# A change to a kernel

A Trainium2 kernel in raw Bass. Each change is traced through the code before it is run; then its result is given, and at the end why.

## The inputs

From the reference program:

~~~python
D_MODEL = 1024
BATCH = 1
SEQ = 512
DEPTH = 1
GDN_HEADS = 4
GDN_HEAD_DIM = 128
GDN_WIDTH = GDN_HEADS * GDN_HEAD_DIM
GDN_CONV = 4
GDN_CHUNK = 64
DIL_HEADS = 8
DIL_HEAD_DIM = 64
DIL_WIDTH = DIL_HEADS * DIL_HEAD_DIM
DIL_PATTERNS = ((128, 1), (512, 4), (2048, 16))
BAND_BLOCK = 128
MIX_WIDTH = GDN_WIDTH + DIL_WIDTH
IN_COLS = 3 * GDN_WIDTH + GDN_WIDTH + 2 * GDN_HEADS + 3 * DIL_WIDTH
D_FF = 2816
FFN_CONV = 3
EPS = 1e-6
DEPTH_2 = 2
GRID_W = 64
CTX_LEN = 256
EXPAND = 2
D_INNER = EXPAND * D_MODEL
HG_HEAD_DIM = 128
HG_HEADS = D_INNER // HG_HEAD_DIM
HG_STREAMS = 5
FT_GROUPS = 8
FT_GROUP_DIM = D_INNER // FT_GROUPS
CHUNK = 64
N_MIXERS = 2
N_HGRN = (DEPTH_2 + 1) // 2
N_FOURIER = DEPTH_2 // 2
_drawn_inputs = setup_inputs
def setup_inputs(seed=0):
    out = dict(first_inputs(seed))
    for name, value in second_inputs(seed + 1).items():
        if name != "x":
            out[name + "_2"] = value
    return out
def setup_inputs(seed=0):
    import zlib
    import numpy as np
    out = dict(_drawn_inputs(seed))
    spreads = {}
    factors = {'norm1_w': 3.5,
     'gdn_norm_w': 6.387,
     'norm2_w': 4.152,
     'final_norm_w': 2.822,
     'ctx_2': 8.0,
     'c_ctx_2': 8.0,
     'ada_b_2': 5.586,
     'norm_g_2': 3.419,
     'hg_lb_logits_2': 6.839,
     'hg_norm_g_2': 6.336}
    for name, (base, spread) in spreads.items():
        noise = np.random.default_rng([zlib.crc32(name.encode()), seed]).standard_normal(out[name].shape)
        drawn = base * np.exp(spread * noise) if base else spread * noise
        out[name] = __import__('jax').numpy.asarray(drawn.astype(out[name].dtype))
    for name, factor in factors.items():
        out[name] = (out[name] * factor).astype(out[name].dtype)
    return out
~~~

## The kernel

This version passes the check below. Parts that the changes do not touch are left out, as marked.

~~~python
from contextlib import ExitStack
import numpy as np
import concourse.bass as bass
from concourse import mybir
F32 = mybir.dt.float32
F32R = mybir.dt.float32r
U32 = mybir.dt.uint32
ALU = mybir.AluOpType
ACT = mybir.ActivationFunctionType
AX = mybir.AxisListType
P = 128
T = 512
TT = T // P
D = 1024
KT = D // P
# ... lines 16 to 26 left out
NST, NSPLIT, NLIN = 4, 3, 3
# ... lines 28 to 31 left out
ROWS = {}
_at = 0
for _name, _n in [("norm1", 8), ("norm2", 8), ("final1", 8), ("conv", 48), ("gdn_norm", 1),
# ... lines 35 to 77 left out
def make_units():
    units, tiles = [], []
    def add(w, rows, col, x, start=True, stop=True, ctx=False, back=0):
# ... lines 81 to 85 left out
    raws = [dict(w="ada_w", layer=l, rows=(4 * kh, 4), col=j * 2 * P, lin=False, raw=(l * BLOCKS + j) * 2 + kh)
            for l in range(2) for j in range(BLOCKS) for kh in range(2)]
    late = raws[32:]
    for t in range(28):
        add("w_in", (0, 8), t * P if t < 16 else O_B + (t - 16) * P, "h")
    units.extend(raws[:32])
    for n in range(KT):
        add("w_out", (0, 8), n * P, "g")
    for r in ROUND:
        for j in r:
            for half in range(2):
                add("w_up", (0, 8), half * FF + j * P, "h")
        for n in range(KT):
            add("w_down", (r[0], len(r)), n * P, "g")
    for hd in range(HG):
        for s in range(5):
            add("hg_w_in", (0, 8), s * E_IN + hd * P, "h", ctx=s in (1, 2, 3))
    for n in range(EARLY):
        add("hg_w_out", (0, 8), n * P, "h", stop=False)
    units.extend(late)
    for n in range(EARLY):
        add("hg_w_out", (8, 8), n * P, "g", start=False, back=EARLY - 1 - n)
    for n in range(EARLY, KT):
        add("hg_w_out", (0, 8), n * P, "h", stop=False)
        add("hg_w_out", (8, 8), n * P, "g", start=False)
    for half in range(2):
        for gi in range(4 * half, 4 * half + 4):
            for part in range(2):
                for c in range(2):
                    add("ft_w_in", (0, 8), part * E_IN + (2 * gi + c) * P, "f" if part == 0 else "h")
        for n in range(KT):
            add("ft_w_out", (8 * half, 8), n * P, "g")
# ... lines 118 to 125 left out
def view(ap, dims, off=0):
    return bass.AP(tensor=ap.tensor, offset=ap.offset + off, ap=[list(ap.ap[0])] + [list(x) for x in dims])
def build(nc, d, out, upto=99, debug=None):
# ... lines 129 to 132 left out
    with ctx:
        sems = {}
        def S(name):
            if name not in sems:
                sems[name] = ctx.enter_context(nc.semaphore("s_" + name))
            return sems[name]
# ... lines 139 to 155 left out
        ones = at("ones", 122, [P, P])
        sq = at("sq", 122.5, [P, 2, T])
        hf = at("hf", 126.5, [P, 2, T])
# ... lines 159 to 162 left out
        qkv = at("qkv", A0 + 8, [P, 12, T])
# ... lines 164 to 166 left out
        bqkv = at("bqkv", A0 + 32, [P, 12, T])
        raw = at("raw", A0 + 56, [P, 2, T + 8])
# ... lines 169 to 176 left out
        w8 = at("w8", A0 + 70.75, [P, KT, 8])
        w8h = at("w8h", A0 + 72.25, [P, KT, 8], F32R)
        w8l = at("w8l", A0 + 72.5, [P, KT, 8], F32R)
# ... lines 180 to 215 left out
        vcT = sq
        ctok = hf
        st2 = rs
        rsy = hf
# ... lines 220 to 231 left out
        fh = at("fh", A0 + 42, [P, KT, T], F32R)
        fl = at("fl", A0 + 58, [P, KT, T], F32R)
        otok = at("otok", A0 + 42, [P, TT, D])
        xg = at("xg", A0 + 58, [P, KT, T])
        rscol = small[:, 240:244]
        sscol, r1col = small[:, 244:248], small[:, 192:196]
        bank = [ctx.enter_context(nc.psum_tensor(f"bank{i}", [P, 512], F32)) for i in range(8)]
        mcol = bank[7][:, 2 * P:2 * P + 96]
# ... lines 240 to 245 stand in the diff
        eps2 = small[:, 3:4]
        pick = small[:, 1:3]
        ada = small[:, 32:128]
        lb, oml = small[:, 128:160], small[:, 160:192]
        acoef = small[:, 192:240]
        beta, ggc, gcc, egc, kec = (gs[:, 16 * i:16 * i + 16] for i in range(5))
        ab = gs[:, 80:96]
        t1, t2 = gs[:, 96:128], gs[:, 128:160]
        nmx, den, rden = gs[:, 192:224], gs[:, 224:256], gs[:, 256:288]
        block = ctx.enter_context(nc.Block())
        def raw_view(u):
            return view(stage[:, u["slot"], 0, 0:1], [[2 * P, 4], [1, 2 * P]])
        def tile_last(t):
            return tiles[t][-1]
# ... lines 260 to 268 left out
        late_units = [u for u in units if not u["lin"] and u["raw"] >= 32]
        raw_last = {u["raw"] // 2: u for u in units if not u["lin"]}
# ... lines 271 to 290 left out
        def _(sp):
# ... lines 292 to 316 left out
            sp.dma_start(w8[:], d["w_in"][0, :, O_BA:O_BA + 8].rearrange("(k p) c -> p k c", p=P)).then_inc(S("cst_in"), 16)
# ... lines 318 to 345 left out
            def settle(self, back=0):
                name, value = self.past[-1 - back]
                self.eng.wait_ge(S(name), value)
        def evac_name(t):
            return f"evac{t % NLIN}"
        @block.tensor
        def _(pe):
            pos = [0]
            def unit(u, first_x=None, between=iter(()), ks=None, slots=(1, 5)):
                slot, nk = u["slot"], u["rows"][1]
                if not u["lin"]:
                    j, kh = u["raw"] // 2, u["raw"] % 2
                    if u["raw"] == 0:
                        pe.wait_ge(S("silc_ready"), 2)
                    vec = silp_late if u["raw"] >= 32 else silp
                    if u["raw"] == 32:
# ... lines 362 to 375 left out
                if u["start"] and t >= NLIN:
                    pe.wait_ge(S(evac_name(t)), t // NLIN)
                s = l % NSPLIT
                ks = ks or list(range(nk))
                for k in ks:
# ... lines 381 to 385 left out
                    pe.matmul(bank[t % NLIN][:], wh[:, s, k, :], xh[:, k, :], start=a, stop=False)
                    pe.matmul(bank[t % NLIN][:], wh[:, s, k, :], xl[:, k, :], start=False, stop=False)
                    mm = pe.matmul(bank[t % NLIN][:], wl[:, s, k, :], xh[:, k, :], start=False, stop=b)
                    if k in slots:
                        next(between, None)
                if u["ctx"]:
                    next(between, None)
# ... lines 393 to 404 left out
                mm.then_inc(S("unit_done"), 1)
# ... lines 406 to 412 left out
            def whole_tile(t):
# ... lines 414 to 417 left out
                pe.wait_ge(S(evac_name(t)), t // NLIN)
                for k in range(KT):
                    pe.wait_ge(S("x_whole"), KT * WHOLE[t] + k + 1)
                    mm = pe.matmul(bank[t % NLIN][:], stage[:, u["slot"], k, :], whole(k), start=(k == 0), stop=(k == KT - 1))
                    mm.then_inc(S("whole_mm" if k < KT - 1 else "unit_done"), 1)
            def units_to(tile, first_x=None, between=iter(())):
                while True:
                    u = units[pos[0]]
                    unit(u, first_x, between)
# ... lines 427 to 430 left out
            def two_tiles(t, name, base, tail):
# ... lines 432 to 436 left out
                def product(u, k):
                    w, o = u["lin_no"] % NSPLIT, bank[u["tile"] % NLIN]
# ... lines 439 to 441 left out
                    if k == nk - 1:
                        mm.then_inc(S("unit_done"), 1)
                for i, u in enumerate(pair):
                    pe.wait_ge(S(f"stage_free{u['slot']}"), u["load"] + 1)
                    if u["start"]:
                        pe.wait_ge(S(evac_name(u["tile"])), u["tile"] // NLIN)
# ... lines 448 to 455 left out
            def sum_of(m, part, width=T, b=3, buf=sq):
# ... lines 457 to 460 left out
                pe.matmul(bank[b][:, 0:width], ones[:], buf[:, part, 0:width], start=(part == 0), stop=(part == 1)
                          ).then_inc(S("sq_used"), 1)
            def double_sum():
                for part in range(2):
                    for b, c, buf in ((4, epsones, sq), (4, ones, facc)):
                        if part == 0:
                            pe.wait_ge(S("sq_add"), SQ_ADDS[3] + 12)
                        else:
                            pe.wait_ge(S("sq_ready"), KT * 2 + 2 * KT - (buf is sq))
                        pe.matmul(bank[b][:], c[:], buf[:, part, :], start=(part == 0 and buf is sq), stop=(part == 1 and buf is facc)
                                  ).then_inc(S("sq_used"), 1)
                for part in range(2):
# ... lines 473 to 481 stand in the diff
                if k == 0:
                    pe.wait_ge(S(f"stage_free{u['slot']}"), u["load"] + 1)
                pe.wait_ge(S("h_ready"), k + 1)
                pe.matmul(bank[0][:], wh[:, 0, k, :], hh[:, k, :], start=(k == 0), stop=False)
                pe.matmul(bank[0][:], wh[:, 0, k, :], hl[:, k, :], start=False, stop=False)
                mm = pe.matmul(bank[0][:], wl[:, 0, k, :], hh[:, k, :], start=False, stop=(k == KT - 1))
                if k == KT - 1:
                    mm.then_inc(S("unit_done"), 1)
# ... lines 490 to 509 left out
                first_products(k)
            def turn_raw(k):
                if k >= 2:
                    pe.wait_ge(S("xT_ev"), k - 1)
                for a in range(TT):
                    mm = pe.transpose(bank[4 + k % 2][:, a * P:(a + 1) * P], xtok[:, a, k * P:(k + 1) * P], ident[:])
                mm.then_inc(S("xT_ps"), 1)
            for t in range(28):
                if t:
# ... lines 519 to 540 stand in the diff
                if a == 0:
                    for t in (25, 26, 27):
                        pe.wait_ge(S(evac_name(t)), t // NLIN + 1)
                elif a >= 2:
                    pe.wait_ge(S("vb_ev"), a - 1)
                for j in range(4):
                    mm = pe.transpose(bank[1 + a % 2][:, j * P:(j + 1) * P], bqkv[:, 8 + j, a * P:(a + 1) * P], ident[:])
                mm.then_inc(S("vb_T"), 1)
            def scores(n):
# ... lines 550 to 553 left out
                pe.matmul(bank[0][:, 0:(i + 1) * P], bqkv[o:o + 64, h // 2, i * P:(i + 1) * P],
                          bqkv[o:o + 64, 4 + h // 2, 0:(i + 1) * P], start=True, stop=True).then_inc(S("s_done"), 1)
# ... lines 556 to 565 left out
            def weigh(hp):
# ... lines 567 to 569 left out
                for j in range(TT):
                    for i in range(2):
                        o = 64 * i
                        mm = pe.matmul(bank[2][o:o + 64, j * P:T], bqkv[:, 8 + hp, j * P + o:j * P + o + 64],
# ... lines 574 to 588 left out
            for c in range(TT):
# ... lines 590 to 592 left out
                for h in range(4):
                    mm = pe.matmul(bank[3][:, h * P:(h + 1) * P], ones[:], G["ug"][:, h, :], start=True, stop=True)
# ... lines 595 to 598 left out
                else:
                    pe.wait_ge(S("l2_rs"), 8)
                    pe.wait_ge(S("l2_done"), 8)
                for h in range(4):
                    pe.matmul(bank[4][:, h * P:(h + 1) * P], qkv[:, 4 + h, tok], qkv[:, 4 + h, tok], start=True, stop=True)
                for h in range(4):
                    pe.matmul(bank[5][:, h * P:(h + 1) * P], qkv[:, 4 + h, tok], qkv[:, h, tok], start=True, stop=True)
                for h in range(4):
                    mm = pe.transpose(bank[6][:, h * P:(h + 1) * P], qkv[:, 8 + h, tok], ident[:])
# ... lines 608 to 610 left out
                for h in range(4):
                    mm = pe.transpose(bank[3][:, h * P:(h + 1) * P], qkv[:, 4 + h, tok], ident[:])
# ... lines 613 to 684 left out
            for h in range(4):
                pe.wait_ge(S("l2_sq"), 9 + h)
                pe.matmul(bank[3 + h][:], ones[:], head_square(h), start=True, stop=True).then_inc(S("l2_sum"), 1)
            first = units[pos[0]:pos[0] + 2]
            pe.wait_ge(S("ob_lo"), 4)
            for u in first:
                assert u["w"] == "w_out"
                w, o = u["lin_no"] % NSPLIT, bank[u["tile"] % NLIN]
                pe.wait_ge(S(f"stage_free{u['slot']}"), u["load"] + 1)
                pe.wait_ge(S(evac_name(u["tile"])), u["tile"] // NLIN)
# ... lines 695 to 698 left out
            for k in range(4):
                pe.wait_ge(S("oa_lo"), k + 1)
                for u in first:
                    w, o = u["lin_no"] % NSPLIT, bank[u["tile"] % NLIN]
# ... lines 703 to 705 left out
                    if k == 3:
                        mm.then_inc(S("unit_done"), 1)
# ... lines 708 to 739 left out
            def turn_values(h):
                tv = T_HG + 5 * h + 3
                pe.wait_ge(S(evac_name(tv)), tv // NLIN + 1)
# ... lines 743 to 816 left out
            def meansq(h):
# ... lines 818 to 820 left out
                pe.matmul(bank[3][:], ones[:], vcT[:, 1, :], start=True, stop=True).then_inc(S("ms_mm"), 1)
# ... lines 822 to 890 left out
            def turn_x(k):
                pe.wait_ge(S(evac_name(T_HO + k)), (T_HO + k) // NLIN + 1)
# ... lines 893 to 910 left out
            for a in range(TT):
                mm = pe.matmul(bank[7][:, a:a + 1], rs[0:1, a * P:(a + 1) * P], ones[0:1, 0:1], start=True, stop=True)
# ... lines 913 to 931 left out
            for gi in range(GROUPS):
# ... lines 933 to 935 left out
                for g in range(2):
                    if g == 0:
                        pe.wait_ge(S(evac_name(t + 1)), (t + 1) // NLIN + 1)
# ... lines 939 to 961 left out
            for a in range(TT):
                for part in range(2):
                    mm = pe.matmul(bank[3][:, a:a + 1], sq[:, part, a * P:(a + 1) * P], ones[:, 0:1], start=(part == 0), stop=(part == 1))
# ... lines 965 to 967 left out
        def _(act):
            do = Own(act, "act_chain")
            A = nc.scalar
            def high(l):
# ... lines 972 to 975 left out
                if l >= NSPLIT:
                    act.wait_ge(S("unit_done"), l - NSPLIT + 1)
# ... lines 978 to 983 left out
            def finish_tile(t):
                highs_behind(t)
                act.wait_ge(S("unit_done"), tile_last(t) + 1)
            def evac(t, ins):
                do(ins, evac_name(t), t // NLIN + 1)
            def square_of(m, n, src, name, value, width=T):
                if n < 2 and m > 1:
                    act.wait_ge(S("sq_used"), SQ_SUMS[m])
                elif n < 2:
                    act.wait_ge(S("l2_sum"), 12)
# ... lines 994 to 996 left out
                do(A.activation(sq[:, n % 2, 0:width], src, ACT.Square), "sq_ready")
                if m == 3:
                    if n == 0:
                        act.wait_ge(S("flo"), FT)
                    do(A.activation(facc[:, n % 2, :], src, ACT.Square, scale=vcol("final1", n)), "sq_ready")
            def root(dst, src, width=T, value=None, bias=halfeps):
                do(A.activation(small[:, 252:253], halfeps, ACT.Ln))
                act.wait_ge(S("sq_used"), value)
                do(A.activation(dst[:, 0:width], src[:, 0:width], ACT.Ln, scale=1.0 / D, bias=bias))
                do.settle()
                do(A.activation(dst[:, 0:width], dst[:, 0:width], ACT.Exp, scale=-0.5), "rs_ready")
            def split_high(m, dst, width=T, shift=None, k=None):
                for k in range(KT) if k is None else [k]:
                    act.wait_ge(S("hf_ready"), KT * HF[m] + k + 1)
                    if shift:
                        do(A.activation(dst[:, k, :], hf[:, k % 2, 0:width], ACT.Identity, bias=shift(k)), "hh_ready")
                    else:
                        do(A.activation(dst[:, k, :], hf[:, k % 2, 0:width], ACT.Copy), "hh_ready")
            def residual_tiles(t0, m):
                for n in range(KT):
# ... lines 1017 to 1036 stand in the diff
                if j >= 2:
                    act.wait_ge(S("mod_mm"), j - 1)
                do(A.activation((modrow if j < 16 else modrow_late)[:, j % 2, :], bank[7][:, 0:2 * P], ACT.Copy), "mod_ev")
            def rows_in(name, src):
                r0, n = ROWS[name]
                done = 0
                while done < n:
                    a = r0 + done
                    k = min(n - done, P - a % P)
                    act.dma_start(rowsT[a % P:a % P + k, a // P, :], src[done:done + k, :]).then_inc(S("rows_in"), 16)
# ... lines 1047 to 1052 left out
            rows_in("conv", d["conv_qkv_w"].rearrange("a i (k p) -> (a i k) p", p=P))
# ... lines 1054 to 1066 left out
            do(A.activation(small[:, 252:253], halfeps, ACT.Ln))
            act.wait_ge(S("ss_ready"), TT)
            do(A.activation(r1col, sscol, ACT.Ln, scale=1.0 / D, bias=halfeps))
            do.settle()
            do(A.activation(r1col, r1col, ACT.Exp, scale=-0.5), "rs_ready")
            do.settle()
            for a in (2, 3):
                do(A.activation(xn[:, a, :], xtok[:, a, :], ACT.Copy, scale=r1col[:, a:a + 1]), "xn_act")
# ... lines 1075 to 1078 left out
            for k in range(KT):
                act.wait_ge(S("xn_T"), k + 1)
                do(A.activation(hh[:, k, :], bank[[3, 5, 6, 7][k % 4]][:], ACT.Copy, scale=vcol("norm1", k)), "hh_ready")
                if k in (3, 7):
                    high(1 if k == 3 else 2)
            act.wait_ge(S("set_dve"), 5)
            do(A.activation(lb, lb, ACT.Exp))
            do(A.activation(oml, oml, ACT.Exp), "lb_exp")
            def silu_conv(t):
                act.wait_ge(S("conv_done"), t + 1)
                do(A.activation(qkv[:, t, :], hf[:, t % 2, :], ACT.Silu), "silu_done")
# ... lines 1090 to 1099 stand in the diff
                    if t == 0:
                        act.wait_ge(S("set_dve"), 6)
                    if t >= 2:
                        act.wait_ge(S("conv_done"), t - 1)
                    evac(t, A.activation(raw[:, t % 2, 3:3 + T], bank[t % NLIN][:], ACT.Copy))
                elif t < 16:
                    evac(t, A.activation(zT[:, t - 12, :], bank[t % NLIN][:], ACT.Silu))
                else:
# ... lines 1108 to 1136 stand in the diff
            for a in range(TT):
                act.wait_ge(S("vb_T"), a + 1)
                do(A.activation(bqkv[:, 8:12, a * P:(a + 1) * P], bank[1 + a % 2][:].rearrange("p (j c) -> p j c", c=P), ACT.Copy), "vb_ev")
            def weights(n):
                w = (n % 4 + 1) * P
                act.wait_ge(S("nmx_ready"), n + 1)
                do(A.activation(sm[:, n % 2, 0:w], sm[:, n % 2, 0:w], ACT.Exp, scale=-1.0, bias=nmx[:, n:n + 1]), "pexp")
            def place(n):
# ... lines 1145 to 1163 left out
            for c in range(TT):
# ... lines 1165 to 1167 left out
                do(A.activation(G["xt"][:], view(ident[:], [[0, 4], [1, P]]), ACT.Copy), "xt_one")
                act.wait_ge(S("dif"), c + 1)
                do(A.activation(G["ee"][:], G["ee"][:], ACT.Exp))
                do(A.activation(G["eg"][:], heads4(bank[3]), ACT.Exp))
                do(A.activation(kec[:, 4 * c:4 * c + 4], kec[:, 4 * c:4 * c + 4], ACT.Exp), "eex")
# ... lines 1173 to 1190 left out
                if c == TT - 1:
                    do.settle()
                    for h in range(4):
                        do(A.activation(head_square(h), oT[:, h, :], ACT.Square), "l2_sq")
# ... lines 1195 to 1198 left out
            for h in range(4):
                act.wait_ge(S("l2_sum"), 9 + h)
                do(A.activation(head_square(h), bank[3 + h][:], ACT.Ln, scale=1.0 / P, bias=halfeps), "l2_ln")
            high(tiles[T_OUT][0] + 1)
            for h in range(4):
                act.wait_ge(S("l2_ln"), 9 + h)
                do(A.activation(head_square(h), head_square(h), ACT.Exp, scale=-0.5), "l2_rs")
# ... lines 1206 to 1217 left out
            for r, (t0, t1_) in enumerate(ffn_tiles):
                for j in range(len(ROUND[r])):
                    for half in range(2):
# ... lines 1221 to 1226 left out
                        evac(t, A.activation(fraw[:, 2 * (p % 2) + half, 2:2 + T], bank[t % NLIN][:], ACT.Copy))
# ... lines 1228 to 1245 left out
            root(rs2, bank[4], value=SQ_SUMS[5] - 2, bias=eps2)
            for k in range(KT):
                act.wait_ge(S("hf_ready"), KT * HF[3] + k + 1)
                do(A.activation(whole(k), whole(k), ACT.Identity, bias=shift(0, 0)(k)), "x_whole")
# ... lines 1250 to 1261 left out
            def aux_states(g):
                act.wait_ge(S("b6"), 4 * g + 4)
                do(A.activation(view(ST[:, 0, 0, 0:1], [[7 * P, 2], [1, P]]), bank[6][:, 0:CT].rearrange("p (d c) -> p d c", c=P),
# ... lines 1265 to 1278 left out
            def ones_ahead(g):
                do(A.activation(QQ[:], view(ones[:], [[0, 8], [1, P]]), ACT.Copy), "qq_one")
            def head_root(g):
# ... lines 1282 to 1284 left out
                do(A.activation(rsy[:, 1, :], bank[3][:], ACT.Ln, scale=1.0 / P, bias=halfeps), "ms_ln")
                do.settle()
                do(A.activation(rsy[:, 1, :], rsy[:, 1, :], ACT.Exp, scale=-0.5), "rs_head")
            def y_high(h):
# ... lines 1289 to 1291 left out
                src = yA[:, h, :] if h < 8 else yB[:, h - 8, :]
                dst = hh[:, h, :] if h < 8 else gh[:, h - 8, :]
                do(A.activation(dst, src, ACT.Copy), "y_hi")
            for h in range(HG + 1):
# ... lines 1296 to 1298 left out
                if h < HG:
# ... lines 1300 to 1302 left out
                    do(A.activation(sgt[:, 0, :], bank[t % NLIN][:], ACT.Sigmoid), "sg_q")
# ... lines 1304 to 1318 left out
                if h < HG:
                    for dr in range(2):
# ... lines 1321 to 1325 left out
                        evac(t + 1 + dr, A.activation(sgf[:, dr, :], bank[(t + 1 + dr) % NLIN][:], ACT.Sigmoid))
# ... lines 1327 to 1330 left out
                if h < HG:
# ... lines 1332 to 1335 left out
                    do(A.activation(vT[:], bank[(t + 3) % NLIN][:], ACT.Copy), evac_name(t + 3), (t + 3) // NLIN + 1)
# ... lines 1337 to 1344 left out
                if h < HG:
# ... lines 1346 to 1348 left out
                    do(A.activation(sgt[:, 1, :], bank[(t + 4) % NLIN][:], ACT.Sigmoid), "sg_z")
                if h:
# ... lines 1351 to 1353 left out
                    do(A.activation(vcT[:, 1, :], bank[6][:], ACT.Square), "osq")
# ... lines 1355 to 1362 left out
            for n in range(KT):
                square_of(5, n, xT[:, n, :], evac_name(T_HO + n), (T_HO + n) // NLIN + 1)
# ... lines 1365 to 1374 left out
            for k in range(KT):
# ... lines 1376 to 1379 left out
                do(A.activation(ftmp[:, k % 2, :], bank[4 + k % 2][:], ACT.Copy, scale=coef(2)(k)), "ft_ev")
# ... lines 1381 to 1383 left out
            for gi in range(GROUPS):
                t = ft_tiles[gi // 4] + 4 * (gi % 4)
                for c in range(2):
# ... lines 1387 to 1389 left out
                    do(A.activation(uT[:, c, :], bank[(t + c) % NLIN][:], ACT.Copy), evac_name(t + c), (t + c) // NLIN + 1)
                def z_gate(c):
# ... lines 1392 to 1394 left out
                    do(A.activation(zsg[:, c, :], bank[(t + 2 + c) % NLIN][:], ACT.Sigmoid), "zsg")
# ... lines 1396 to 1412 left out
            for n in range(KT):
                square_of(6, n, xT[:, n, :], evac_name(t0 + n), (t0 + n) // NLIN + 1)
# ... lines 1415 to 1417 left out
            do(A.activation(small[:, 252:253], halfeps, ACT.Ln))
            act.wait_ge(S("sq_used"), SQ_SUMS[6] + 1)
            do(A.activation(rscol, bank[3][:, 0:TT], ACT.Ln, scale=1.0 / D, bias=halfeps))
            do.settle()
            do(A.activation(rscol, rscol, ACT.Exp, scale=-0.5), "rs_ready")
            do.settle()
            act.wait_ge(S("x_final"), KT + 1)
            for a in range(2, TT):
                do(A.activation(otok[:, a, :], otok[:, a, :], ACT.Copy, scale=rscol[:, a:a + 1]), "out_ready")
        @block.vector
        def _(dve):
            do = Own(dve, "dve_chain")
            X = nc.vector
            def evac(t, ins):
                do(ins, evac_name(t), t // NLIN + 1)
            def finish_tile(t):
                dve.wait_ge(S("unit_done"), tile_last(t) + 1)
            def weight_low(l):
# ... lines 1436 to 1440 left out
                do(X.tensor_tensor(wl[:, l % NSPLIT, 0:nk, :], stage[:, u["slot"], 0:nk, :],
                                   wh[:, l % NSPLIT, 0:nk, :].bitcast(F32), ALU.subtract),
                   f"stage_free{u['slot']}", u["load"] + 1)
            def weights_behind(t):
                for l in behind(t):
                    if l + NSPLIT < tiles[T_OUT][0] or l >= tiles[T_OUT][0]:
                        weight_low(l + NSPLIT)
            def scaled(k, width, src, coef, r):
                do(X.scalar_tensor_tensor(hf[:, k % 2, 0:width], src[:, k, :], coef(k), r[:, 0:width], ALU.mult, ALU.mult),
                   "hf_ready")
            def low(k, m, width, shift, dst_hi, dst_lo):
                dve.wait_ge(S("hh_ready"), KT * m + k + 1)
                if shift:
                    ins = X.scalar_tensor_tensor(dst_lo[:, k, :], hf[:, k % 2, 0:width], shift(k), dst_hi[:, k, :].bitcast(F32),
                                                 ALU.add, ALU.subtract)
                else:
                    ins = X.tensor_tensor(dst_lo[:, k, :], hf[:, k % 2, 0:width], dst_hi[:, k, :].bitcast(F32), ALU.subtract)
                do(ins, "h_ready")
            def whole_norm(t, coef, r, ready, m):
                for k in range(KT):
                    do(X.scalar_tensor_tensor(whole(k), xT[:, k, :], coef(k), r[:], ALU.mult, ALU.mult), ready)
                for k in range(KT):
# ... lines 1463 to 1465 left out
                    do(X.tensor_tensor(hl[:, k, :], whole(k), hh[:, k, :].bitcast(F32), ALU.subtract), "h_ready")
                    if k == 2:
                        u = lin_units[tiles[t][0]]
                        dve.wait_ge(S("unit_done"), tile_last(t) + 1)
                        do(X.tensor_copy(small[:, 250:251], small[:, 0:1]), f"stage_free{u['slot']}", u["load"] + 1)
            def residual(t, n, gate=None):
                finish_tile(t)
                if gate is None:
                    evac(t, X.tensor_tensor(xT[:, n, :], xT[:, n, :], bank[t % NLIN][:], ALU.add))
                else:
                    evac(t, X.scalar_tensor_tensor(xT[:, n, :], bank[t % NLIN][:], gate(n), xT[:, n, :], ALU.mult, ALU.add))
            def running(m, n, width=T):
# ... lines 1478 to 1482 left out
                do(X.tensor_tensor(sq[:, n % 2, 0:width], sq[:, n % 2, 0:width], sq[:, (n - 1) % 2, 0:width], ALU.add), "sq_add")
                if m == 3:
                    do(X.tensor_tensor(facc[:, n % 2, :], facc[:, n % 2, :], facc[:, (n - 1) % 2, :], ALU.add), "sq_add")
            do(X.memset(ones[:], 1.0), "set_dve")
            do(X.memset(halfeps, EPS), "set_dve")
            do(X.memset(silp[:], 0.0), "set_dve")
            for a in range(TT):
# ... lines 1490 to 1492 left out
                do(X.tensor_tensor_reduce(view((hf, sq)[a % 2][:, 0, 0:1], [[1, D]]), xtok[:, a, :], xtok[:, a, :], 1.0, 0.0, ALU.mult, ALU.add, sscol[:, a:a + 1]), "ss_ready")
# ... lines 1494 to 1498 left out
            for k in range(KT):
                dve.wait_ge(S("hh_ready"), k + 1)
                do(X.scalar_tensor_tensor(hl[:, k, :], bank[[3, 5, 6, 7][k % 4]][:], vcol("norm1", k), hh[:, k, :].bitcast(F32),
                                          ALU.mult, ALU.subtract), "h_ready")
# ... lines 1503 to 1509 left out
            do(X.tensor_tensor(lb, L0, mxl, ALU.subtract), "set_dve")
            do(X.tensor_tensor(oml, L1, mxl, ALU.subtract), "set_dve")
            dve.wait_ge(S("lb_exp"), 1)
            do.settle()
            do(X.tensor_tensor(mxl, lb, oml, ALU.add))
            do.settle()
            do(X.reciprocal(mxl, mxl))
            do.settle()
            do(X.tensor_tensor(lb, lb, mxl, ALU.mult))
# ... lines 1519 to 1561 stand in the diff
                if n >= 2:
                    dve.wait_ge(S("p_ready"), n - 1)
                do(X.tensor_tensor_reduce(sm[:, n % 2, 0:w], bank[0][:, 0:w], dneg[:, T - w:T], -0.125, 3.0e38, ALU.add, ALU.min,
                                          nmx[:, n:n + 1]), "nmx_ready")
            def back(n):
                w = (n % 4 + 1) * P
                dve.wait_ge(S("pexp"), n + 1)
                if n >= 2:
                    dve.wait_ge(S("pT_done"), n - 1)
                do(X.tensor_tensor_reduce(pr[:, n % 2, 0:w], sm[:, n % 2, 0:w], dcnt[:, T - w:T], 1.0, 0.0, ALU.mult, ALU.add,
                                          den[:, n:n + 1]))
                do.settle()
                do(X.reciprocal(rden[:, n:n + 1], den[:, n:n + 1]))
                do.settle()
                do(X.tensor_scalar(pr[:, n % 2, 0:w], pr[:, n % 2, 0:w], rden[:, n:n + 1], None, ALU.mult), "p_ready")
            def pair_low(hp):
                dve.wait_ge(S("ob_hi"), hp + 1)
                do(X.tensor_tensor(gl[:, 4 + hp, :], bank[2][:], gh[:, 4 + hp, :].bitcast(F32), ALU.subtract), "ob_lo")
            def attention_tail(n):
                if n:
                    back(n - 1)
# ... lines 1583 to 1588 stand in the diff
                if c:
                    dve.wait_ge(S("o_ev"), c)
                for h in range(4):
                    do(X.tensor_scalar(G["ug"][:, h, :], up, ggc[:, 4 * c + h:4 * c + h + 1], None, ALU.mult),
                       "ug" if h == 3 else None)
                dve.wait_ge(S("gr"), c + 1)
                for h in range(4):
                    do(X.tensor_scalar(G["ee"][:, h, :], bank[3][:, h * P:(h + 1) * P], gcc[:, 4 * c + h:4 * c + h + 1], 0.0,
                                       ALU.subtract, ALU.min))
                do(X.tensor_tensor(kec[:, 4 * c:4 * c + 4], view(bank[3][:, 0:1], [[P, 4]], P - 1), gcc[:, 4 * c:4 * c + 4],
                                   ALU.subtract), "dif")
# ... lines 1600 to 1613 left out
                do(X.copy_predicated(G["xt"][:], view(gmask[:, 0, :], [[0, 4], [1, P]]), G["lt"][:]), "x1")
# ... lines 1615 to 1620 left out
                do(X.tensor_tensor(G["qdec"][:], qkv[:, 0:4, tok], G["eg"][:], ALU.mult))
                for l in range(1, 7):
                    attention_tail(8 * c + l)
                    front(8 * c + l)
                    mask = view(gmask[:, l, :], [[0, 4], [1, P]])
# ... lines 1626 to 1636 left out
                if c:
                    dve.wait_ge(S("PS"), c)
                    do(X.tensor_tensor(G["u"][:], G["u"][:], bank[3][:].rearrange("p (h c) -> p h c", c=P), ALU.subtract), "u")
                else:
                    do(X.tensor_copy(small[:, 250:251], small[:, 0:1]), "u")
                if c < TT - 1:
# ... lines 1643 to 1645 left out
                    else:
                        for h in range(4):
                            do(X.scalar_tensor_tensor(G["st"][:, h, :], G["st"][:, h, :], G["eg"][:, h, P - 1:P],
                                                      bank[5][:, h * P:(h + 1) * P], ALU.mult, ALU.add),
# ... lines 1650 to 1654 left out
            def delta_low(h):
                dve.wait_ge(S("oa_hi"), h + 1)
                do(X.tensor_tensor(gl[:, h, :], oT[:, h, :], gh[:, h, :].bitcast(F32), ALU.subtract), "oa_lo")
            for i in range(8, 12):
                h = i - 8
                dve.wait_ge(S("l2_rs"), i + 1)
                do(X.scalar_tensor_tensor(oT[:, h, :], oT[:, h, :], vcol("gdn_norm"), head_square(h), ALU.mult, ALU.mult), "l2_done")
# ... lines 1662 to 1667 left out
            bias = ROWS["ada_b"][0]
            dve.wait_ge(S("mod_mm"), 16)
            do(X.tensor_tensor(ada[:, 0:48:2], mcol[:, 0:48:2], V[:, bias:bias + 24], ALU.add))
            do(X.tensor_tensor(ada[:, 1:32:2], mcol[:, 1:32:2], V[:, bias:bias + 16], ALU.add), "ada0")
            do.settle()
            def coefficients(i, l, s):
                g0 = ROWS["norm_g"][0] + 8 * l
                do(X.scalar_tensor_tensor(acoef[:, 8 * i:8 * i + 8], view(ada, [[2, 8]], (24 * l + 8) * 2 + s), 1.0, V[:, g0:g0 + 8],
                                          ALU.add, ALU.mult))
# ... lines 1677 to 1683 left out
            for n in range(KT):
                residual(T_OUT + n, n)
                running(1, n)
                if n < KT - 1:
                    weights_behind(T_OUT + n)
            dve.wait_ge(S("rs_ready"), 2)
            whole_norm(T_UP, lambda k: vcol("norm2", k), rs, "x_whole", 1)
            weights_behind(T_OUT + KT - 1)
            p = 0
            for r, (t0, t1_) in enumerate(ffn_tiles):
                for j in range(len(ROUND[r])):
                    for half in range(2):
                        t = t0 + 2 * j + half
                        jj = ROUND[r][j] + half * FT
                        weights_behind(t)
                        dve.wait_ge(S(evac_name(t)), t // NLIN + 1)
                        i = 2 * (p % 2) + half
                        a, w = facc[:, i, :], fraw[:, i, :]
                        do(X.tensor_scalar(a, w[:, 0:T], vcol("ffn_conv", jj), None, ALU.mult))
                        for k in range(1, 3):
                            do.settle()
                            do(X.scalar_tensor_tensor(a, w[:, k:k + T], vcol("ffn_conv", 2 * FT * k + jj), a, ALU.mult, ALU.add),
# ... lines 1706 to 1710 left out
                    do(X.tensor_tensor(gl[:, j, :], a, gh[:, j, :].bitcast(F32), ALU.subtract), "flo")
# ... lines 1712 to 1714 left out
                for n in range(KT):
                    if r == 2:
                        residual(t1_ + n, n)
                        running(3, n)
                        if n < KT - 1:
                            weights_behind(t1_ + n)
                        continue
                    weights_behind(t1_ + n)
# ... lines 1723 to 1732 left out
            def x1_norm(k):
                do(X.scalar_tensor_tensor(xT[:, k, :], xT[:, k, :], vcol("final1", k), rs[:], ALU.mult, ALU.mult))
            dve.wait_ge(S("rs_ready"), 4)
            whole_norm(T_HG, coef(3), rs2, "hf_ready", 3)
            weights_behind(T_HG - 1)
            do(X.tensor_tensor(ada[:, 48:64:2], mcol[:, 48:64:2], V[:, bias + 24:bias + 32], ALU.add), "ada1")
# ... lines 1739 to 1744 left out
            def context(g):
                dve.wait_ge(S("cevac"), 3 * g + 2)
                for dr in range(2):
                    do(X.tensor_scalar(sgc[:, dr, :], sgc[:, dr, :], col(oml, dr, g), col(lb, dr, g), ALU.mult, ALU.add))
# ... lines 1749 to 1751 left out
                do(X.tensor_scalar(kcx[:], sgc[:], -1.0, 1.0, ALU.mult, ALU.add))
                f0, f1, q0, q1 = sgc[:, 0, :], sgc[:, 1, :], qcx[:, 0, :], qcx[:, 1, :]
                r0 = view(f0[:, 0:1], [[-1, CT - 1]], CT - 1)
                do(X.tensor_tensor_scan(view(q0[:, 0:1], [[-1, CT - 1]], CT - 2), r0, r0, 1.0, ALU.mult, ALU.bypass))
# ... lines 1756 to 1758 left out
            def start(g):
                dve.wait_ge(S(evac_name(T_HG + 5 * g + 2)), (T_HG + 5 * g + 2) // NLIN + 1)
                for dr in range(2):
                    do(X.tensor_scalar(PP[:, dr, :], sgf[:, dr, :], col(oml, dr, g), col(lb, dr, g), ALU.mult, ALU.add),
# ... lines 1763 to 1766 left out
                do(X.tensor_scalar(KK[:], PP[:], -1.0, 1.0, ALU.mult, ALU.add))
                dve.wait_ge(S("qq_one"), g + 1)
                do.settle()
            def produce(g, pi, between=None):
# ... lines 1771 to 1776 left out
                if pi == 0:
                    do.settle()
                    do(X.tensor_tensor(kc, KK[:, 0, :], KK[:, 1, :], ALU.add), "lv_rdy")
# ... lines 1780 to 1785 left out
                do(X.tensor_tensor(view(kc[:, 0:1], flat), view(KK[:, 0, 0:1], sel), view(QQ[:, 0, 0:1], sel), ALU.mult))
                do.settle(1)
                do(X.tensor_tensor(view(qc[:, 0:1], flat), view(q[:, 0:1], flat),
                                   view(PP[:, 0, 0:1], [[2 * n, nb], [n - T, 2], [1, n]], T), ALU.mult), "lv_rdy")
                do.settle(1)
                do(X.tensor_tensor(view(QQ[:, 0, 0:1], [[T + n, 2], [2 * n, nb], [1, n]]),
                                   view(QQ[:, 0, 0:1], [[T + n, 2], [2 * n, nb], [1, n]]),
                                   view(PP[:, 0, 0:1], [[T - 2 * n + 1, 2], [2 * n, nb], [0, n]], 2 * n - 1), ALU.mult))
                if pi == 7:
                    do.settle()
                    part = [[T + P, 2], [1, 3 * P]]
                    do(X.tensor_tensor(view(QQ[:, 0, 0:1], part), view(KK[:, 0, 0:1], part), view(QQ[:, 0, 0:1], part), ALU.mult),
                       "ke_rdy")
                if between:
                    between()
# ... lines 1801 to 1803 left out
                do(X.tensor_tensor(view(PP[:, 0, 0:1], [[T - n, 2], [2 * n, nb], [1, n]], n),
                                   view(PP[:, 0, 0:1], [[T - n, 2], [2 * n, nb], [1, n]], n),
# ... lines 1806 to 1813 left out
            def states(g):
                dve.wait_ge(S("b6e"), 4 * g + 4)
                for i in range(3):
                    for dr in range(2):
                        a, to = (i, i + 1) if dr == 0 else (3 - i, 2 - i)
                        last = a * P + (P - 1 if dr == 0 else 0)
# ... lines 1820 to 1984 left out
~~~

## The check

Each version is built for the chip and then run in the instruction-level simulator with its race detector on. The run must end, and the outputs must be finite and agree with the reference within bounds. A version can fail by a data race, a semaphore race, a deadlock, NaN or inf, wrong values, a read of memory that it has not written, or a refusal by the build. The simulator fills memory that was never written with NaN and refuses most reads of bytes that still belong to an earlier tile.

## Change 1, to the kernel above

~~~diff
--- before.py
+++ after.py
@@ -240,6 +240,8 @@
         def vcol(name, i=0):
             c = ROWS[name][0] + i
             return V[:, c:c + 1]
+        def l2buf(i):
+            return bqkv[:, (8, 9, 10, 11, 1, 2, 3, 5)[i], :]
         def head_square(h):
             return (sq, hf)[h // 2][:, h % 2, :]
         halfeps = small[:, 0:1]
@@ -473,9 +475,9 @@
                     pe.matmul(bank[3][:], ones[:], sq[:, part, :], start=(part == 0), stop=(part == 1)).then_inc(S("sq_used"), 1)
             def col_sum(i):
                 pe.wait_ge(S("l2_sq"), i + 1)
-                if i >= 2:
-                    pe.wait_ge(S("l2_ln"), i - 1)
-                pe.matmul(bank[4 + i % 2][:], ones[:], sq[:, i % 2, :], start=True, stop=True
+                if i >= 4:
+                    pe.wait_ge(S("l2_ln"), i - 3)
+                pe.matmul(bank[4 + i % 4][:], ones[:], l2buf(i), start=True, stop=True
                           ).then_inc(S("l2_sum"), 1)
             def first_products(k):
                 u = units[0]
@@ -519,22 +521,24 @@
                     units_to(t)
                 if t < KT:
                     turn_raw(t)
-                if t in range(16, 24, 2):
-                    col_sum(t - 16)
-                    col_sum(t - 15)
-                if t == 22:
+                if t == 9:
+                    pe.wait_ge(S("xT_ev"), KT)
+                if t in (9, 12):
+                    for i in range(4):
+                        col_sum(i + (4 if t == 12 else 0))
+                if t == 5:
                     pe.wait_ge(S("gate_dve"), 1)
                     for k in range(KT):
                         for w, x_ in ((w8h, hh), (w8h, hl), (w8l, hh)):
                             mm = pe.matmul(bank[3][0:8, :], w[:, k, :], x_[:, k, :], start=(k == 0 and w is w8h and x_ is hh),
                                            stop=(k == KT - 1 and w is w8l))
                     mm.then_inc(S("gate_pe"), 1)
-                if t == 23:
+                if t == 7:
                     pe.wait_ge(S("gate_act"), 2)
                     for a in range(TT):
                         pe.transpose(bank[3][:, a * 8:a * 8 + 8], rs[0:8, a * P:(a + 1) * P], ident[0:8, 0:8])
                     pe.matmul(bank[3][:, 64:72], ones[0:1, :], t1[0:1, 0:8], start=True, stop=True).then_inc(S("gate_pe"), 1)
-                if t == 26:
+                if t == 14:
                     pe.wait_ge(S("gate_dve"), 3)
                     pe.matmul(bank[3][:, 80:96], cst[:, 0:P], ggc, start=True, stop=True).then_inc(S("gate_pe"), 1)
             for a in range(TT):
@@ -1017,20 +1021,6 @@
                     square_of(m, n, xT[:, n, :], evac_name(t0 + n), (t0 + n) // NLIN + 1)
                     if n < KT - 1:
                         highs_behind(t0 + n)
-            def col_roots(i, eps_scale, between):
-                for n in (i, i + 1):
-                    act.wait_ge(S("l2_sum"), n + 1)
-                    if n >= 2:
-                        act.wait_ge(S("l2_done"), n - 1)
-                    do(A.activation(hf[:, n % 2, :], bank[4 + n % 2][:], ACT.Ln, scale=eps_scale, bias=halfeps), "l2_ln")
-                between()
-                for n in (i, i + 1):
-                    act.wait_ge(S("l2_ln"), n + 1)
-                    do(A.activation(hf[:, n % 2, :], hf[:, n % 2, :], ACT.Exp, scale=-0.5), "l2_rs")
-            def col_square(i, src):
-                if i >= 2:
-                    act.wait_ge(S("l2_sum"), i - 1)
-                do(A.activation(sq[:, i % 2, :], src, ACT.Square), "l2_sq")
             def mod_rows(j):
                 u = raw_last[j]
                 act.wait_ge(S(f"stage_free{u['slot']}"), u["load"] + 1)
@@ -1090,10 +1080,6 @@
             act.wait_ge(S("set_dve"), 3)
             do(A.activation(silp[:, :, 0], V[:, ROWS["c"][0]:ROWS["c"][0] + 8], ACT.Silu), "silc_ready")
             do(A.activation(silp[:, :, 1], V[:, ROWS["c_ctx"][0]:ROWS["c_ctx"][0] + 8], ACT.Silu), "silc_ready")
-            def square_pair(i, last):
-                if i < last:
-                    for n in (i, i + 1):
-                        col_square(n, qkv[:, n, :])
             for t in range(28):
                 finish_tile(t)
                 if t < 12:
@@ -1108,29 +1094,37 @@
                     evac(t, A.activation(bqkv[:, t - 16, :], bank[t % NLIN][:], ACT.Copy))
                 if 1 <= t <= 12:
                     silu_conv(t - 1)
-                if t == 15:
-                    act.wait_ge(S("silu_done"), 12)
-                    square_pair(0, 8)
-                if t in range(16, 24, 2):
-                    col_roots(t - 16, 1.0, lambda: square_pair(t - 14, 8))
-                if t == 14:
+                if t == 3:
                     act.wait_ge(S("cst_in"), 8 * 16)
                     do(A.activation(w8h[:], w8[:], ACT.Copy), "gate_act")
-                if t == 23:
+                if t in (6, 10):
+                    act.wait_ge(S("silu_done"), 4 if t == 6 else 8)
+                    for i in range(4) if t == 6 else range(4, 8):
+                        do(A.activation(l2buf(i), qkv[:, i, :], ACT.Square), "l2_sq")
+                if t == 6:
                     act.wait_ge(S("gate_pe"), 1)
                     do(A.activation(rs[0:8, :], bank[3][0:8, :], ACT.Copy), "gate_act")
-                if t == 24:
+                if t == 8:
                     act.wait_ge(S("gate_pe"), 2)
                     b3 = bank[3][:, 0:32].rearrange("p (a c) -> p a c", c=8)
                     do(A.activation(beta.rearrange("p (a c) -> p a c", c=4), b3[:, :, 0:4], ACT.Sigmoid))
                     do(A.activation(ab[:, 4:8], bank[3][:, 68:72], ACT.Copy))
                     do(A.activation(ab[:, 0:4], bank[3][:, 64:68], ACT.Exp), "gate_act")
-                if t == 25:
+                if t == 12:
+                    act.wait_ge(S("gate_exp"), 1)
+                    do(A.activation(t2[:, 16:32], t2[:, 16:32], ACT.Ln, bias=1.0), "gate_act")
+                if t in (9, 12):
+                    i0 = 0 if t == 9 else 4
+                    for i in range(i0, i0 + 4):
+                        act.wait_ge(S("l2_sum"), i + 1)
+                        do(A.activation(l2buf(i), bank[4 + i % 4][:], ACT.Ln, scale=1.0, bias=halfeps), "l2_ln")
+                    for i in range(i0, i0 + 4):
+                        act.wait_ge(S("l2_ln"), i + 1)
+                        do(A.activation(l2buf(i), l2buf(i), ACT.Exp, scale=-0.5), "l2_rs")
+                if t == 9:
                     act.wait_ge(S("gate_dve"), 2)
-                    do(A.activation(t2[:, 16:32], t2[:, 16:32], ACT.Exp, scale=-1.0))
-                    do.settle()
-                    do(A.activation(t2[:, 16:32], t2[:, 16:32], ACT.Ln, bias=1.0), "gate_act")
-                if t == 27:
+                    do(A.activation(t2[:, 16:32], t2[:, 16:32], ACT.Exp, scale=-1.0), "gate_exp")
+                if t == 15:
                     act.wait_ge(S("gate_pe"), 3)
                     do(A.activation(gcc, bank[3][:, 80:96], ACT.Copy))
                     do(A.activation(egc, bank[3][:, 80:96], ACT.Exp), "gate_act")
@@ -1519,43 +1513,42 @@
             do.settle()
             do(X.tensor_scalar(oml, lb, -1.0, 1.0, ALU.mult, ALU.add))
             do(X.memset(raw[:, :, 0:3], 0.0), "set_dve")
-            for t in range(12):
+            for t in range(25):
                 weights_behind(t)
                 if t < KT:
                     dve.wait_ge(S("xT_ps"), t + 1)
                     do(X.tensor_copy(xT[:, t, :], bank[4 + t % 2][:]), "xT_ev")
-                dve.wait_ge(S(evac_name(t)), t // NLIN + 1)
-                if t >= 2:
-                    dve.wait_ge(S("silu_done"), t - 1)
-                a, r = hf[:, t % 2, :], raw[:, t % 2, :]
-                do(X.tensor_scalar(a, r[:, 0:T], vcol("conv", t), None, ALU.mult))
-                for i in range(1, 4):
+                if t < 12:
+                    dve.wait_ge(S(evac_name(t)), t // NLIN + 1)
+                    if t >= 2:
+                        dve.wait_ge(S("silu_done"), t - 1)
+                    a, r = hf[:, t % 2, :], raw[:, t % 2, :]
+                    do(X.tensor_scalar(a, r[:, 0:T], vcol("conv", t), None, ALU.mult))
+                    for i in range(1, 4):
+                        do.settle()
+                        do(X.scalar_tensor_tensor(a, r[:, i:i + T], vcol("conv", 12 * i + t), a, ALU.mult, ALU.add),
+                           "conv_done" if i == 3 else None)
+                if t == 4:
+                    dve.wait_ge(S("gate_act"), 1)
+                    do(X.tensor_tensor(w8l[:], w8[:], w8h[:].bitcast(F32), ALU.subtract), "gate_dve")
+                if t == 8:
+                    dve.wait_ge(S("gate_act"), 3)
+                    b3 = bank[3][:, 0:32].rearrange("p (a c) -> p a c", c=8)
+                    do(X.tensor_tensor(t2[:, 0:16].rearrange("p (a c) -> p a c", c=4), b3[:, :, 4:8],
+                                       view(ab, [[0, 4], [1, 4]], 4), ALU.add))
                     do.settle()
-                    do(X.scalar_tensor_tensor(a, r[:, i:i + T], vcol("conv", 12 * i + t), a, ALU.mult, ALU.add),
-                       "conv_done" if i == 3 else None)
-            for t in range(12, 15):
-                weights_behind(t)
-            dve.wait_ge(S("gate_act"), 1)
-            do(X.tensor_tensor(w8l[:], w8[:], w8h[:].bitcast(F32), ALU.subtract), "gate_dve")
-            weights_behind(15)
-            for i in range(8):
-                weights_behind(16 + i)
-                dve.wait_ge(S("l2_rs"), i + 1)
-                do(X.scalar_tensor_tensor(qkv[:, i, :], qkv[:, i, :], 128.0 ** -0.5 if i < 4 else 1.0, hf[:, i % 2, :],
-                                          ALU.mult, ALU.mult), "l2_done")
-            weights_behind(24)
-            dve.wait_ge(S("gate_act"), 3)
-            b3 = bank[3][:, 0:32].rearrange("p (a c) -> p a c", c=8)
-            do(X.tensor_tensor(t2[:, 0:16].rearrange("p (a c) -> p a c", c=4), b3[:, :, 4:8],
-                               view(ab, [[0, 4], [1, 4]], 4), ALU.add))
-            do.settle()
-            do(X.scalar_tensor_tensor(t2[:, 16:32], t2[:, 0:16], -1.0, t2[:, 0:16], ALU.mult, ALU.max), "gate_dve")
-            dve.wait_ge(S("gate_act"), 4)
-            do.settle()
-            do(X.scalar_tensor_tensor(t2[:, 16:32], t2[:, 0:16], 0.0, t2[:, 16:32], ALU.max, ALU.add))
-            do.settle()
-            do(X.scalar_tensor_tensor(ggc.rearrange("p (a c) -> p a c", c=4), t2[:, 16:32].rearrange("p (a c) -> p a c", c=4),
-                                      -1.0, view(ab, [[0, 4], [1, 4]]), ALU.mult, ALU.mult), "gate_dve")
+                    do(X.scalar_tensor_tensor(t2[:, 16:32], t2[:, 0:16], -1.0, t2[:, 0:16], ALU.mult, ALU.max), "gate_dve")
+                if t in (10, 13):
+                    for i in range(0, 4) if t == 10 else range(4, 8):
+                        dve.wait_ge(S("l2_rs"), i + 1)
+                        do(X.scalar_tensor_tensor(qkv[:, i, :], qkv[:, i, :], 128.0 ** -0.5 if i < 4 else 1.0, l2buf(i),
+                                                  ALU.mult, ALU.mult), "l2_done")
+                if t == 13:
+                    dve.wait_ge(S("gate_act"), 4)
+                    do(X.scalar_tensor_tensor(t2[:, 16:32], t2[:, 0:16], 0.0, t2[:, 16:32], ALU.max, ALU.add))
+                    do.settle()
+                    do(X.scalar_tensor_tensor(ggc.rearrange("p (a c) -> p a c", c=4), t2[:, 16:32].rearrange("p (a c) -> p a c", c=4),
+                                              -1.0, view(ab, [[0, 4], [1, 4]]), ALU.mult, ALU.mult), "gate_dve")
             def front(n):
                 w = (n % 4 + 1) * P
                 dve.wait_ge(S("s_done"), n + 1)
@@ -1583,6 +1576,7 @@
                 if n > 8 and n % 8 == 2:
                     pair_low(n // 8 - 1)
             dve.wait_ge(S("gate_act"), 5)
+            dve.wait_ge(S("unit_done"), tile_last(27) + 1)
             up = cst[:, 0:P]
             for c in range(TT):
                 tok = slice(c * P, (c + 1) * P)
~~~

### Trace

**Step 1, the hunks in order.**
- `l2buf(i)` is new: `bqkv` tiles 8, 9, 10, 11, 1, 2, 3, 5.
- `col_sum` uses banks 4 to 7, waits `l2_ln >= i - 3` from i = 4, and reads `l2buf(i)`, not `sq`.
- PE loop: column sums move to t = 9 and 12, gate matmuls to 5, 7 and 14 (bank 3, `gate_pe` 1, 2, 3). A wait `xT_ev >= KT` is added at 9.
- ACT: `col_roots`, `col_square` and `square_pair` go. Work lands at t = 3, 6, 8, 9, 10, 12, 15; semaphore `gate_exp` is new.
- DVE: one loop of 25 trips holds transposed copies, convolutions, gate arithmetic and q/k scaling.
- DVE waits for `unit_done` of tile 27 before the delta loop.

**Step 2, counts.** `gate_act`: t = 3 gives 1, t = 6 gives 2, t = 8 gives 3 (only the last of three activations names it), t = 12 (Ln) gives 4, t = 15 gives 5. `gate_dve`: 1 at DVE t = 4, 2 at 8, 3 at 13. `gate_pe`: 1, 2, 3 at PE t = 5, 7, 14. `l2_sq`, `l2_sum`, `l2_ln`, `l2_rs` and `l2_done` each still reach 8, so the later `9 + h` waits and `l2_sum` 12 keep their values. Each has one incrementing engine. `weights_behind` still runs for 0 to 24 once each.

**Step 3, can the early gate chain lock?**
- For its gate work ACT t = 3 waits only for `cst_in >= 128`. The w8 load stands in SP's printed code; the other seven lines are left out.
- DVE t = 4 runs conv 4 (evac of tile 4, `silu_done >= 3` from ACT t = 3), then `gate_act >= 1`.
- PE t = 5 issues its tile and `turn_raw(5)` before `gate_dve >= 1`. DVE reaches that with evac 4 and xT 4, both earlier.
- ACT t = 6 needs tile 6, which PE issues after its t = 5 gate work, then `conv_done >= 6` from DVE t = 5, whose `xT_ps >= 6` came before that gate. Then `gate_pe >= 1`.
- PE t = 7 waits `gate_act >= 2` after tile 7 and `turn_raw(7)`; ACT t = 6 supplies it without tile 7.
- ACT t = 8 waits `conv_done >= 8` (DVE t = 7), then `gate_pe >= 2`. DVE t = 8 runs its convolution before `gate_act >= 3`. No cycle appears.

**Step 4, the column sums, first group.** ACT t = 6 waits `silu_done >= 4` and squares `qkv` 0 to 3. PE t = 9 waits `xT_ev >= 8` (DVE t = 7), then sums into banks 4 to 7. ACT t = 9 first takes `silu_conv(8)`, needing `conv_done` 9, which DVE t = 8 makes ahead of its gate wait. Ln and Exp follow, then `gate_dve >= 2`. DVE t = 10 finishes conv 10 and then waits `l2_rs` 1 to 4. Conv 10 needs `silu_done >= 9`, issued at ACT t = 9. The chain ends.

**Step 5, second group.** ACT t = 10 has `silu_done >= 8` and squares 4 to 7. PE t = 12 waits `l2_sq` 5 to 8 and `l2_ln` 1 to 4. ACT t = 11 and 12 need `conv_done` 11 and 12; DVE makes 11 before its t = 10 scaling and 12 at t = 11. ACT t = 12 takes `gate_exp` and the four roots; DVE t = 13 waits `l2_rs` 5 to 8 and `gate_act` 4, then gives `gate_dve` 3. PE t = 14 has issued tile 14 before that wait, so ACT t = 14 proceeds; ACT t = 15 gets `gate_pe` 3. Weights for tile 14 come three tiles ahead by `l + NSPLIT`; the body of `behind` is left out, but its calls keep their order.

**Step 6, do the new banks collide?** Banks 4 and 5 were read by DVE's xT copies: `xT_ev >= KT` closes them. Banks 6 and 7 were last read in the opening hh/hl loop, ACT first; DVE follows `hh_ready`, and PE's first products wait `h_ready` to 8. On reuse, `l2_ln >= i - 3` means ACT has read the same bank. Bank 7 is used for `mod_rows` by raw units queued after the 28 tiles. Bank 3: gate products, ACT's `rs` copy, then transposes behind `gate_act` 2; ACT and DVE reads lie behind `gate_dve` 3 before columns 80:96 are written. The collision rule in the Trainium skill's "PSUM — Partial Sum Buffer" is respected by these waits.

**Step 7, buffers in `bqkv`.** Could an evac overwrite `l2buf` while DVE still scales? Tile 17 is the first that hits one (slot 1). ACT t = 15 waits `gate_pe` 3, which follows `gate_dve` 3, issued after all eight scalings on strictly FIFO DVE, with the final ggc write settled behind them. PE's reads are covered by `l2_sum`. Ln, which writes `l2buf` over the squares, waits `l2_sum`, so PE has finished the squares; Exp waits `l2_ln`; DVE waits `l2_rs`. Every byte is written by a square first.

Can `bqkv` memory still hold something early? It spans A0+32 to A0+56. Placements of `xtok`, `xn` and `rowsT` are left out. Slots 1, 2, 3, 5 are written at ACT t = 10, after tile 10 and hence after `turn_raw(7)`. Slots 8 to 11 (A0+48 to A0+56) are written at t = 6, after tile 6 but possibly before `turn_raw(6)` and `turn_raw(7)`. An overlap with `xtok` there would race; no printed line places it there. This stays a residual risk.

**Step 8, small operands.** `t2[:, 0:16]` is written at DVE t = 8 and settled there, so the settle dropped at t = 13 guards nothing new. `t2[:, 16:32]` goes DVE, ACT Exp, `gate_exp`, ACT Ln, `gate_act` 4, DVE. Its ACT read-after-write has a real wait. The same-engine hazard named in "VectorE: DVE Perf Modes" is met by the settles before both dependent instructions. `w8l` is a DVE write into an F32R tile as before. `hf` now serves only the convolutions, with `silu_done >= t - 1` before each reuse.

**Step 9, what did the late `gate_act` 5 protect?** Formerly it came after tile 27, so DVE could overwrite operands of the products. Now it comes at t = 15, and `unit_done >= tile_last(27) + 1` restores the PE side. ACT's evac of 25 to 27 may still run when DVE writes `G["ug"]`, but PE waits those evacs at a = 0 before its following transposes, so `gr` comes later. Bank 3's earlier ACT reads at t = 15 are before those evacs. `ggc`, `gcc` and `egc` are ordered by `gate_act` 5. `G["ug"]`'s address is left out; an alias with `zT` or `bqkv` would hurt.

**Step 10, weighing.** Counts agree, no wait cycle exists in the printed lines, and values are algebraically unchanged. The riskiest access is the evac into `bqkv` slot 1 at t = 17 over a live root, closed by `act.wait_ge(S("gate_pe"), 3)` at t = 15. Unseen overlays of `bqkv` early on are the remaining doubt, and would show as a data race. The forecast is a pass.

Verdict before the run: it passes the check (chance of passing: 79 in 100).

### Result

The version passed the check.

## Why change 1 passed

A near version failed with a data race:

~~~text
RaceCondition: Single-core race (core 0)
WRITE(g_tt_95) without proper synchronization with prior op READ(hl_54) which is PE instruction #707, but this WRITE is only synchronized with PE instructions through #705.
Prior Instruction I-1562 :  PE Matmult out=[dt.float32@bank1_set:[[512, 128], [1, 512]]] in=[dt.float32r@hl_54_set:[[4096, 128], [1, 512]], dt.float32r@wh_51_set+1024:[[3072, 128], [1, 128]]] start_tensor_calc=False stop_tensor_calc=False tile_size=(128, 128) tile_position=(0, 0) 
[cut]
~~~

From that version to this one:

~~~diff
--- before.py
+++ after.py
@@ -1577,4 +1577,5 @@
                     pair_low(n // 8 - 1)
             dve.wait_ge(S("gate_act"), 5)
+            dve.wait_ge(S("unit_done"), tile_last(27) + 1)
             up = cst[:, 0:P]
             for c in range(TT):
~~~

The riskiest place is the start of the delta loop. The wait `dve.wait_ge(S("gate_act"), 5)` used to be met by ACT at t = 27, after `finish_tile(27)`. It therefore also told DVE that PE had finished the 28 tiles. The change produces that increment at t = 15. The semaphore value is unchanged, but it no longer covers tiles 16 to 27.

`dve.wait_ge(S("unit_done"), tile_last(27) + 1)` puts that order back.

The near version lacks only this line. Its message names a write to `g_tt_95` against PE #707, which reads `hl_54` and writes bank 1; the write is ordered only through #705. The operand `wh_51_set+1024` is split slot 1, k = 0, so #707 is the second product of a tile. Tile 25 fits bank 1. Its predecessor, tile 24, is likely the last one DVE knew of, through `weights_behind(24)`, whose inner wait is left out.

The message is cut before the writer. It is likely the first DVE write, `G["ug"]`, which stands before the `gr` wait; the name-to-address map is not printed.

The rule comes from the code and the message: a wait covers only what preceded its increment. The early gate and root chains hold through `gate_act`, `gate_exp`, `gate_dve`, `gate_pe`, `l2_sq`, `l2_sum`, `l2_ln` and `l2_rs`.

On a chip. No chip run of this version is shown, and a pass in the simulator leaves that open.

The trace in hindsight. The forecast was right. Step 9 decided it: it saw that `gate_act` 5 had moved from t = 27 to t = 15 and named the added wait.

Step 8 is false where it says "`hf` now serves only the convolutions". `head_square(2)`, `head_square(3)` and `scaled` still use `hf`; within this loop the convolutions are its sole writers. Nothing depended on it.

Step 9 considered aliases with `zT` or `bqkv` for the ACT side; the message shows an overlap with `hl`, which its PE-side wait covers.

The result settles, for the checker, the doubt in step 7 about `bqkv` slots 8 to 11 over unseen placements, and the one about `G["ug"]`. Steps 5, 7 and 9 rested partly on left-out lines.

To carry over. When a change makes a semaphore increment earlier while keeping its value, list what the old increment also ordered, such as PE's last operand reads before aliased scratch is written, and find the wait that now carries it.
